# A change to a kernel

A Trainium2 kernel in raw Bass. Each change is traced through the code before it is run; then its result is given, and at the end why.

## The inputs

From the reference program:

~~~python
D_MODEL = 1024
BATCH = 1
SEQ = 512
DEPTH = 1
CHUNK = 64
BAND_PREV = 8
BAND = (BAND_PREV + 1) * CHUNK
REL_CLIP = 256
N_REL = REL_CLIP + CHUNK
W_A = D_MODEL // 2
HEAD_A = 64
H_A = W_A // HEAD_A
W_B = D_MODEL // 2
HEAD_B = 64
H_B = W_B // HEAD_B
DECAY_LORA = 64
A_LORA = 64
GATE_LORA = 128
D_FF = 4 * D_MODEL
ATT_COLS = 3 * W_A
RWKV_COLS = 3 * W_B + DECAY_LORA + A_LORA + GATE_LORA
GATE_COLS = 2 * D_MODEL
IN_COLS = ATT_COLS + RWKV_COLS + GATE_COLS
RMS_EPS = 1e-6
GN_EPS = HEAD_B * 1e-5
NEG_INF = -1e30
DEPTH_2 = 2
N_EVEN = (DEPTH_2 + 1) // 2
N_ODD = DEPTH_2 // 2
MIX_WIDTH = D_MODEL
HALF = MIX_WIDTH // 2
ML_HEADS = 4
ML_HD = HALF // ML_HEADS
ML_CHUNK = 64
FOX_HEADS = 8
FOX_HD = HALF // FOX_HEADS
FOX_QBLOCK = 128
SSM_HEADDIM = 64
SSM_HEADS = HALF // SSM_HEADDIM
SSM_GROUPS = 2
SSM_HPG = SSM_HEADS // SSM_GROUPS
SSM_STATE = 128
SSM_CONV = 4
SSM_CHUNK = 128
SSM_CONV_CH = HALF + 2 * SSM_GROUPS * SSM_STATE
POOL_WINDOWS = (2, 4, 8, 16)
FFN_CONV = 3
def setup_inputs(seed=0):
    out = dict(first_inputs(seed))
    for name, value in second_inputs(seed + 1).items():
        if name != "x":
            out[name + "_2"] = value
    return out
def setup_inputs(seed=0):
    import zlib
    import numpy as np
    out = dict(_drawn_inputs(seed))
    spreads = {}
    factors = {'ev_ml_norm_2': 8.0,
     'od_conv_b_2': 8.0,
     'od_d_skip_2': 8.0,
     'od_ssm_norm_2': 8.0,
     'od_pool_b_2': 8.0,
     'od_pool_scale_2': 2.824,
     'ffn_conv_b_2': 6.562}
    for name, (base, spread) in spreads.items():
        noise = np.random.default_rng([zlib.crc32(name.encode()), seed]).standard_normal(out[name].shape)
        drawn = base * np.exp(spread * noise) if base else spread * noise
        out[name] = __import__('jax').numpy.asarray(drawn.astype(out[name].dtype))
    for name, factor in factors.items():
        out[name] = (out[name] * factor).astype(out[name].dtype)
    return out
~~~

## The kernel

This version passes the check below. Parts that the changes do not touch are left out, as marked.

~~~python
from contextlib import ExitStack
import numpy as np
import concourse.bass as bass
from concourse import mybir
F32 = mybir.dt.float32
F32R = mybir.dt.float32r
BF16 = mybir.dt.bfloat16
I32 = mybir.dt.int32
ALU = mybir.AluOpType
ACT = mybir.ActivationFunctionType
AX_X = mybir.AxisListType.X
P = 128
# ... lines 13 to 15 left out
KD = D // P
# ... lines 17 to 27 left out
RMS_EPS = 1e-6
LN_EPS = 1e-5
GN_EPS = HD * 1e-5
# ... lines 31 to 60 left out
def merge_order():
    order = [("gate", 0)]
# ... lines 63 to 67 left out
    at, out = 0, {}
# ... lines 69 to 74 left out
        self.sem, self.base = sem, 0
    def at(self, n):
        return self.base + n
# ... lines 78 to 81 left out
        self.sem, self.n = sem, 0
# ... lines 83 to 88 left out
class Weights:
    def __init__(self, raw, split, landed, high_done, low_done, unit_used, source, n_units):
        self.raw, self.split, self.landed, self.source, self.n_units = raw, split, landed, source, n_units
        self.high_done, self.low_done, self.unit_used = high_done, low_done, unit_used
        self.block, self.loaded, self.highs, self.lows, self.used = 0, 0, 0, 0, 0
# ... lines 94 to 110 left out
    def load(self, sp, upto=None):
# ... lines 112 to 117 left out
    def round_high(self, act, scalar, upto=None):
        while self.highs < (self.ahead() if upto is None else min(self.ahead(), upto)):
# ... lines 120 to 123 left out
            scalar.activation(self.split[:, u % SPLIT, 0, :], self.raw[:, u % RING, :],
                              ACT.Copy).then_inc(self.high_done, 1)
# ... lines 126 to 134 left out
class Before:
    def __init__(self, pe, act, dve, pool, high, ready, counts, order=tuple(range(KD)), among=None):
        self.order, self.among = order, among or {}
        self.pe, self.act, self.dve, self.pool, self.counts = pe, act, dve, pool, counts
        self.high, self.ready = high, ready
    def count(self, signal):
        return sum(n for sig, n in self.counts if sig is signal)
    def close(self):
        for signal, n in self.counts:
            signal.close(n)
def network(nc, x_t, vectors, constants, rel_rev, stream, bias_line, bias_rows, gate_rows, out_t):
    n_units = stream.shape[0]
    ctx = ExitStack()
    with ctx:
# ... lines 149 to 182 left out
        ps = ctx.enter_context(nc.psum_tensor("ps", [P, 8, T], F32))
        def v(name, i=0, n=1, rows=P):
            a = vec_cols[name][0] + i
            return vec[0:rows, a:a + n]
# ... lines 187 to 192 left out
        dve_chain = Chain(sem("dve_chain"))
# ... lines 194 to 222 left out
        norm_pe = Signal(sem("norm_pe"))
        norm_act = Signal(sem("norm_act"))
        norm_dve = Signal(sem("norm_dve"))
        norm_pool = Signal(sem("norm_pool"))
        norm_high = Signal(sem("norm_high"))
        norm_low = Signal(sem("norm_low"))
        norm_low2 = Signal(sem("norm_low2"))
        side_pe, side_act, side_dve = Signal(sem("side_pe")), Signal(sem("side_act")), Signal(sem("side_dve"))
        V, S, TE, G = nc.vector, nc.scalar, nc.tensor, nc.gpsimd
        def bank(b, a=0, n=T, rows=slice(0, P)):
            return ps[rows, b, a:a + n]
# ... lines 234 to 237 left out
        def split_product(pe, out, n_k, rhs, signal, n, ready=None, shift=None):
            for k in range(n_k):
                if ready is not None:
                    ready(pe, k)
                high, low = wts.take(pe)
                last = k == n_k - 1
# ... lines 244 to 250 left out
        def first_products(pe, rhs, before):
# ... lines 252 to 254 left out
            def high_part(m, i):
# ... lines 256 to 258 left out
                high, low = weights(m, k)
                TE.matmul(bank(m), high, rhs(0, k), start=(i == 0), stop=False)
                TE.matmul(bank(m), low, rhs(0, k), start=False, stop=False)
            def low_part(m, i):
                k = before.order[i]
                high, _ = weights(m, k)
# ... lines 265 to 274 left out
            for m in range(AT_FIRST):
                for i in range(UNIT - APART, UNIT):
                    if m == 0:
                        before.high(pe, before.order[i])
                    high_part(m, i)
                    if m == 0:
                        before.ready(pe, before.order[i])
# ... lines 282 to 285 left out
        def product(pe, n_tiles, n_k, rhs, read, before=None, beside=None, prior=None, late=None):
# ... lines 287 to 299 left out
        def narrow_halves(pe, name, n):
            for k in range(0, KD, 2):
                for h in range(2):
                    ins = TE.matmul(bank(4, rows=half(h)), v(name, n * (k + h), HD), xt(k + h), start=(k == 0),
                                    stop=(k == KD - 2))
            ins.then_inc(side_pe.sem, 1)
        def weight_programs(block, act=True, before=None):
            u0 = wts.lows
            @block.sync
            def _(sp):
                wts.load(sp)
            @block.gpsimd
            def _(pool):
                if before is not None:
                    wts.subtract_low(pool, G, u0 + 1)
                    before.pool(pool)
                wts.subtract_low(pool, G)
            if act:
                @block.scalar
                def _(a):
                    wts.round_high(a, S)
# ... lines 321 to 324 left out
        def xt(t):
            return x[:, t, :]
        def wt(a):
            return lambda t: w[:, a + t, :]
        SQ_SUM, X_SUM, SQ, NEG_MEAN = 46, 47, 48, 45
        LAST_SQ = SQ + (KD - 1) % 2
        FACTOR, MEAN, SUMS, SPREAD_MEAN = 7, 6, 5, 4
# ... lines 332 to 334 left out
        def column_sums(pe, b, a, tiles):
            for i in range(NT):
                for j, tile in enumerate(tiles):
                    ins = TE.matmul(bank(b, a + i, 1), tile[:, tok(0, i)], one, start=(j == 0),
                                    stop=(j == len(tiles) - 1))
            ins.then_inc(norm_pe.sem, 1)
        def spread_columns(pe, b, at):
            for i in range(NT):
                ins = TE.matmul(bank(b, i * P, P), col[:, at + i:at + i + 1].to_broadcast([P, P]), ident,
                                start=True, stop=True)
            ins.then_inc(norm_pe.sem, 1)
        def factor_pe(pe, squares, dve_n=1):
            column_sums(pe, SUMS, 4, squares)
            pe.wait_ge(norm_dve.sem, norm_dve.at(dve_n))
            spread_columns(pe, FACTOR, 8)
        def factor_act(act, n_pe, eps, mean_of=D):
            act.wait_ge(norm_pe.sem, norm_pe.at(n_pe))
            S.activation(col[:, 8:12], bank(SUMS, 4, 4), ACT.Sqrt, scale=1.0 / mean_of,
                         bias=eps_of[eps]).then_inc(norm_act.sem, 1)
        def factor_dve(dve, n_act):
            dve.wait_ge(norm_act.sem, norm_act.at(n_act))
            V.reciprocal(col[:, 8:12], col[:, 8:12]).then_inc(norm_dve.sem, 1)
        def root_after_linear(act, eps, n_dve):
            act.wait_ge(norm_dve.sem, norm_dve.at(n_dve))
            S.activation(col[:, 8:12], col[:, 4:8], ACT.Sqrt, bias=eps_of[eps]).then_inc(norm_act.sem, 1)
        def squares_after_linear(pe):
            pe.wait_ge(norm_dve.sem, norm_dve.at(0))
            column_sums(pe, SUMS, 4, (w[:, SQ_SUM, :],))
            keep_clock(0, 3)
            pe.wait_ge(norm_act.sem, norm_act.at(0))
            column_sums(pe, FACTOR, 4, (w[:, LAST_SQ, :],))
            keep_clock(0, 4)
            pe.wait_ge(norm_dve.sem, norm_dve.at(2))
            spread_columns(pe, FACTOR, 8)
            keep_clock(0, 9)
        def mean_square_dve(dve):
            square = col[:, 4:8]
            dve.wait_ge(norm_pe.sem, norm_pe.at(1))
            dve_chain.link(dve, V.tensor_scalar(square, bank(SUMS, 4, 4), 1.0 / D, None, ALU.mult))
            dve.wait_ge(norm_pe.sem, norm_pe.at(2))
# ... lines 375 to 387 stand in the diff
            eng.tensor_tensor(xs[:, 1, t, :], src, xs[:, 0, t, :].bitcast(F32), ALU.subtract).then_inc(sig.sem, 1)
        def high_scaled(pe, t):
            pe.wait_ge(norm_high.sem, norm_high.at(t + 1))
        def add_normed(y0, gain):
            def scaled(t):
                return V.scalar_tensor_tensor(w[:, y0 + t, :], w[:, y0 + t, :], v(gain, t), bank(FACTOR), ALU.mult,
                                              ALU.mult)
            def added(t):
                V.tensor_tensor(xt(t), xt(t), w[:, y0 + t, :], ALU.add).then_inc(norm_dve.sem, 1)
            return scaled, added
        def post_mix_pre_ffn():
            scaled, added = add_normed(0, "post_mix_g")
            def act(a):
                root_after_linear(a, RMS_EPS, 1)
                for t in range(KD):
                    a.wait_ge(norm_dve.sem, norm_dve.at(t + 3))
                    S.activation(xs[:, 0, t, :], xt(t), ACT.Identity, scale=v("pre_ffn_g", t)).then_inc(norm_high.sem, 1)
                    S.activation(w[:, FFN_SQUARES + t, :] if t else bank(FFN_SUM), xt(t), ACT.Square
                                 ).then_inc(norm_act.sem, 1)
            def dve(d):
                mean_square_dve(d)
                d.wait_ge(norm_pe.sem, norm_pe.at(3))
                marks = []
                for t in range(KD + 2):
                    if t < KD:
                        marks.append(dve_chain.mark(scaled(t)))
# ... lines 414 to 417 left out
                    if t >= 2:
                        d.wait_ge(norm_high.sem, norm_high.at(t - 1))
                        V.scalar_tensor_tensor(xs[:, 1, t - 2, :], xt(t - 2), v("pre_ffn_g", t - 2),
                                               xs[:, 0, t - 2, :].bitcast(F32), ALU.mult, ALU.subtract
                                               ).then_inc(norm_low.sem, 1)
            return Before(pe=squares_after_linear, act=act, dve=dve, pool=nothing, high=high_scaled,
                          ready=lambda p, t: p.wait_ge(norm_low.sem, norm_low.at(t + 1)),
                          counts=((norm_pe, 3), (norm_act, KD + 1), (norm_dve, KD + 2), (norm_high, KD),
                                  (norm_low, KD)))
        def post_ffn():
            scaled, added = add_normed(36, "post_ffn_g")
            def act(a):
                root_after_linear(a, RMS_EPS, 1)
                for t in range(KD):
                    a.wait_ge(norm_dve.sem, norm_dve.at(t + 3))
                    S.activation(xs[:, 0, t, :], xt(t), ACT.Copy).then_inc(norm_high.sem, 1)
            def dve(d):
                mean_square_dve(d)
                d.wait_ge(norm_pe.sem, norm_pe.at(3))
                in_pairs(d, scaled, added, alone=0)
            def pool(p):
                for t in range(KD):
                    p.wait_ge(norm_high.sem, norm_high.at(t + 1))
                    subtract_low(G, xt(t), t, norm_low2)
# ... lines 442 to 448 stand in the diff
                column_sums(p, SPREAD_MEAN, 4, (w[:, X_SUM, :],))
                p.wait_ge(tile_read.sem, tile_read.at(0))
                column_sums(p, MEAN, 4, (xt(KD - 1),))
                p.wait_ge(norm_dve.sem, norm_dve.at(0))
                column_sums(p, SUMS, 4, (w[:, SQ_SUM, :],))
                p.wait_ge(norm_act.sem, norm_act.at(0))
                column_sums(p, FACTOR, 4, (w[:, LAST_SQ, :],))
                p.wait_ge(norm_dve.sem, norm_dve.at(1))
                spread_columns(p, SPREAD_MEAN, 0)
# ... lines 458 to 469 stand in the diff
                    S.activation(xt(t), xt(t), ACT.Identity, bias=b).then_inc(norm_act.sem, 1)
            def dve(d):
                mean, var = col[:, 0:4], col[:, 4:8]
                early, mean_again, var_again = col[:, 12:16], bank(MEAN, 8, 4), bank(MEAN, 12, 4)
                d.wait_ge(norm_pe.sem, norm_pe.at(1))
                dve_chain.link(d, V.tensor_scalar(early, bank(SPREAD_MEAN, 4, 4), -1.0 / D, None, ALU.mult))
                d.wait_ge(norm_pe.sem, norm_pe.at(2))
                dve_chain.link(d, V.scalar_tensor_tensor(mean_again, bank(MEAN, 4, 4), -1.0 / D, early, ALU.mult,
                                                         ALU.add))
                V.tensor_copy(mean, mean_again).then_inc(norm_dve.sem, 1)
                d.wait_ge(norm_dve.sem, norm_dve.at(1))
                dve_chain.link(d, V.scalar_tensor_tensor(var, mean_again, 1.0, mean, ALU.mult, ALU.mult))
                d.wait_ge(norm_pe.sem, norm_pe.at(3))
                dve_chain.link(d, V.scalar_tensor_tensor(var, bank(SUMS, 4, 4), 1.0 / D, var, ALU.mult, ALU.subtract))
                d.wait_ge(norm_pe.sem, norm_pe.at(4))
                dve_chain.link(d, V.scalar_tensor_tensor(var_again, bank(FACTOR, 4, 4), 1.0 / D, var, ALU.mult, ALU.add))
                V.tensor_scalar(var, var_again, 0.0, None, ALU.max).then_inc(norm_dve.sem, 1)
                factor_dve(d, 1)
# ... lines 488 to 507 stand in the diff
            return ssm_split[:, half, k, :] if k < 4 else pool_split[:, half, k - 4, :]
        def ssm_norm():
            def sums(p):
                p.wait_ge(norm_dve.sem, norm_dve.at(1))
                p.wait_ge(norm_act.sem, norm_act.at(4))
                column_sums(p, SUMS, 4, (w[:, SQS, :], w[:, SQS + 3, :]))
            def spread(p):
                p.wait_ge(norm_dve.sem, norm_dve.at(2))
                spread_columns(p, FACTOR, 8)
            def act(a):
                for t in (2, 3):
                    a.wait_ge(dve_out2.sem, dve_out2.at(t + 1))
                    S.activation(w[:, SQS + t, :], w[:, YS + t, :], ACT.Square).then_inc(norm_act.sem, 1)
                factor_act(a, 1, LN_EPS, mean_of=HALF)
                for t in range(4):
                    a.wait_ge(norm_dve.sem, norm_dve.at(t + 3))
                    S.activation(ssm_split[:, 0, t, :], w[:, YS + t, :], ACT.Copy).then_inc(norm_high.sem, 1)
            def dve(d):
                def low(t):
                    d.wait_ge(norm_high.sem, norm_high.at(t + 5))
                    V.tensor_tensor(ssm_split[:, 1, t, :], w[:, YS + t, :], ssm_split[:, 0, t, :].bitcast(F32),
                                    ALU.subtract).then_inc(norm_low.sem, 1)
                d.wait_ge(norm_act.sem, norm_act.at(3))
                V.tensor_tensor(w[:, SQS, :], w[:, SQS, :], w[:, SQS + 2, :], ALU.add).then_inc(norm_dve.sem, 1)
                factor_dve(d, 5)
                d.wait_ge(norm_pe.sem, norm_pe.at(2))
                for t in range(5):
                    if t < 4:
                        V.scalar_tensor_tensor(w[:, YS + t, :], w[:, YS + t, :], v("ssm_norm", t), bank(FACTOR),
# ... lines 537 to 539 left out
            def high_ready(p, t):
                p.wait_ge(norm_high.sem, norm_high.at(t + 5 if t < 4 else t - 3))
            def ready(p, t):
                if t < 4:
                    p.wait_ge(norm_low.sem, norm_low.at(t + 1))
                else:
                    p.wait_ge(norm_low2.sem, norm_low2.at(t - 3))
            return Before(pe=nothing, act=act, dve=dve, pool=nothing, high=high_ready, ready=ready,
                          order=(4, 5, 6, 7, 0, 1, 2, 3), among={2: sums, 3: spread},
                          counts=((norm_pe, 2), (norm_act, 5), (norm_dve, 6), (norm_high, KD), (norm_low, 4),
                                  (norm_low2, 4), (dve_out2, 4)))
# ... lines 551 to 553 left out
        def split_rows(dve, rows, n, tile, j, rest, rounded, done=None):
            left, part = w[0:n, rest, :], w[0:n, rounded, 0:256].bitcast(BF16)
            src = rows
            for k in range(3):
                dve_chain.link(dve, V.tensor_copy(part, src))
                ins = V.tensor_copy(row_parts(tile, j)[32 * k:32 * k + n], part)
                if k == 2 and done is not None:
                    ins.then_inc(done.sem, 1)
                    continue
# ... lines 563 to 570 left out
            def _(sp):
                def load_x(i):
                    sp.dma_start(x[:, 2 * i:2 * i + 2, :], x_t[2 * i * P:(2 * i + 2) * P].rearrange(
                        "(k p) t -> p k t", p=P)).then_inc(x_landed[i], 16)
                sp.dma_start(vec[:, 0:KD], vectors[:, 0:KD]).then_inc(gain_landed, 16)
                wts.load(sp, 1)
                load_x(0)
                sp.dma_start(w[0:HEADS, 0, 0:BAND_BIAS], rel_rev).then_inc(bias_landed, 16)
                load_x(1)
                wts.load(sp, 2)
                load_x(2)
                wts.load(sp, RING)
                load_x(3)
                sp.dma_start(con[:, :], constants).then_inc(con_landed, 16)
            @block.vector
            def _(dve):
                V.memset(ones[:, :], 1.0).then_inc(ones_made, 1)
                V.memset(one_head[:, :], 0.0)
                dve_chain.link(dve, V.memset(w[0:HEADS, 1:3, :], 0.0))
        YB, YA = 0, 4
        Q1 = 8
        def stage_qkv():
# ... lines 593 to 598 left out
            def _(pe):
                def part(m, first):
                    for k in range(first, first + HALF_K):
                        high, low = (wts.split[:, m, h, k * P:(k + 1) * P] for h in range(2))
                        if m == 0:
                            pe.wait_ge(norm_high.sem, norm_high.at(k + 1))
# ... lines 605 to 632 left out
            def _(sp):
                wts.load(sp, RING + 1)
                sp.wait_ge(dve_out.sem, dve_out.at(1))
                sp.dma_start(bias_line, line[:, 0:DIAG_PAD]).then_inc(dma_out.sem, 16)
                sp.dma_start(vec[:, KD:], vectors[:, KD:]).then_inc(vec_landed, 16)
                sp.wait_ge(dma_out.sem, dma_out.at(16))
                line_of = bass.AP(bias_line.tensor, bias_line.offset, [[DIAG_PAD, HEADS], [0, P], [1, DIAG_PAD]])
                sp.dma_start(bias_rows.rearrange("h (p n) -> h p n", p=P)[:, :, 0:DIAG_PAD], line_of).then_inc(dma_out.sem, 16)
                wts.load(sp, 2 * RING + 1)
                sp.wait_ge(dma_out.sem, dma_out.at(32))
                diagonals = bass.AP(bias_rows.tensor, bias_rows.offset + P,
                                    [[DIAG_PAD, P], [P * (DIAG_PAD + 1), HEADS], [1, T]])
                sp.dma_start(w[:, 20:28, :], diagonals).then_inc(dma_out.sem, 16)
                wts.load(sp)
            @block.gpsimd
            def _(pool):
                wts.subtract_low(pool, G, 2 * SPLIT)
                for t in range(KD):
                    wts.subtract_low(pool, G, t + 2 * SPLIT)
                    pool.wait_ge(norm_high.sem, norm_high.at(KD + t + 1))
                    subtract_low(G, w[:, SPARE[t % 2], :], t, norm_low2)
                wts.subtract_low(pool, G)
            @block.scalar
            def _(act):
                def high(t):
                    act.wait_ge(x_landed[t // 2], 16)
                    S.activation(raw_split[:, 0, t, :], xt(t), ACT.Identity,
                                 scale=v("pre_mix_g", t)).then_inc(norm_high.sem, 1)
                def square(t):
                    S.activation(w[:, SQS[t], :], xt(t), ACT.Square).then_inc(norm_act.sem, 1)
# ... lines 663 to 677 left out
                for m in range(AT_FIRST, N):
                    wts.round_high(act, S, m + SPLIT)
                    t = m - AT_FIRST
                    if t < KD:
                        act.wait_ge(norm_dve.sem, norm_dve.at(t + 3))
                        S.activation(xs[:, 0, t, :], w[:, SPARE[t % 2], :], ACT.Copy).then_inc(norm_high.sem, 1)
            @block.vector
            def _(dve):
                def low(t):
                    dve.wait_ge(norm_high.sem, norm_high.at(t + 1))
# ... lines 688 to 690 left out
                def add_square(t):
                    dve.wait_ge(norm_act.sem, norm_act.at(t + 1))
                    return V.tensor_tensor(squares, squares, w[:, SQS[t], :], ALU.add)
                def normed(t):
                    if t >= 2:
                        dve.wait_ge(norm_low2.sem, norm_low2.at(t - 1))
# ... lines 697 to 721 left out
                dve.wait_ge(norm_pe.sem, norm_pe.at(2))
# ... lines 723 to 746 left out
        def stage_band():
# ... lines 748 to 770 left out
            def _(pe):
# ... lines 772 to 812 left out
                def dense(first, last):
                    for b, k in steps[first:last]:
# ... lines 815 to 823 left out
                        high, low = wts.take(pe)
# ... lines 825 to 830 left out
                pe.wait_ge(norm_low2.sem, norm_low2.at(0))
# ... lines 832 to 891 left out
            def _(act):
# ... lines 893 to 899 left out
                def copy(p):
                    if p >= 2:
                        act.wait_ge(pe_out2.sem, pe_out2.at(p - 1))
                    for hh in range(2):
                        act.wait_ge(pe_out.sem, pe_out.at(2 * p + hh + 1))
                        S.activation(pt[p % 2][hh][:, 0:width(p)], bank(TURN + hh, 0, width(p)),
                                     ACT.Copy).then_inc(act_out2.sem, 1)
# ... lines 907 to 917 left out
            def _(sp):
                for b, (kind, m) in enumerate(BAND_BESIDE):
                    if kind == "gate":
                        wts.load(sp, u0 + m + 2 + RING)
                        sp.wait_ge(tile_read.sem, tile_read.at(b + 1))
                        sp.dma_start(gate_rows[m], w[:, STAGED + m % 4, :]).then_inc(spilled[m % 4], 16)
                wts.load(sp)
            @block.gpsimd
            def _(pool):
                wts.subtract_low(pool, G)
# ... lines 928 to 942 left out
        def stage_rwkv_in():
# ... lines 944 to 991 left out
            def rates_act(act, t):
# ... lines 993 to 1000 left out
                S.activation(w[:, BO + t, :], w[:, AA + t, :], ACT.Identity, scale=v("k_a", t),
                             bias=one_less_ka[:, t:t + 1]).then_inc(act_out2.sem, 1)
# ... lines 1003 to 1092 left out
            def _(pe):
                pe.wait_ge(tile_read.sem, tile_read.at(0))
                product(pe, 14, KD, of(xs), dve_out, beside=beside_pe)
            weight_programs(block, act=False)
            @block.scalar
            def _(act):
                act.wait_ge(dve_out2.sem, dve_out2.at(1))
                for n, m in enumerate(RWKV_ORDER):
                    wts.round_high(act, S, u0 + n + SPLIT)
                    beside_act(act, n)
                    act.wait_ge(tile_ready.sem, tile_ready.at(n + 1))
                    if n >= 2:
                        act.wait_ge(dve_out.sem, dve_out.at(n - 1))
                    S.activation(pads[n % 2][:, 1:T + 1], bank(n % 4), ACT.Copy)
                    S.activation(bank(n % 4), bank(n % 4), ACT.Identity,
                                 scale=one_less_mu[:, m:m + 1]).then_inc(read_act.sem, 1)
            @block.vector
            def _(dve):
                for s in range(4):
                    dve.wait_ge(spilled[s], 16 * len(range(s, len(EARLY_GATES), 4)))
                V.tensor_scalar(one_less_mu, v("shift_mu", 0, 14), -1.0, 1.0, ALU.mult, ALU.add)
                V.tensor_scalar(one_less_ka, v("k_a", 0, 4), -1.0, 1.0, ALU.mult, ALU.add)
                V.memset(pads[0][:, 0:1], 0.0)
                V.memset(pads[1][:, 0:1], 0.0).then_inc(dve_out2.sem, 1)
                dve.wait_ge(dve_out2.sem, dve_out2.at(1))
                for n, m in enumerate(RWKV_ORDER):
                    mixed = w[:, m if m < 4 else m + 4, :]
                    dve.wait_ge(read_act.sem, read_act.at(n + 1))
                    V.scalar_tensor_tensor(mixed, pads[n % 2][:, 0:T], v("shift_mu", m), bank(n % 4), ALU.mult,
                                           ALU.add).then_inc(dve_out.sem, 1)
                    dve.wait_ge(dve_out.sem, dve_out.at(n + 1))
                    beside_dve(dve, n)
# ... lines 1125 to 1140 left out
        def stage_rwkv_chunks():
# ... lines 1142 to 1322 left out
            def _(dve):
# ... lines 1324 to 1367 left out
                def next_state(g, ch):
                    zt = state(g)
                    at = 32 + 8 * g + ch
                    after = col[:, at:at + 5:4].unsqueeze(2).to_broadcast([P, 2, HD])
# ... lines 1372 to 1465 left out
        def stage_merge():
# ... lines 1467 to 1470 left out
            order = [(kind, m, j) for kind, m in merge_order() for j in range(2)
# ... lines 1472 to 1509 left out
            def _(pe):
                norm_mean(pe)
                for n, (kind, m, j) in enumerate(order):
                    if n in between:
                        between[n](pe)
                    if m >= 2 and kind == "gate":
                        pe.wait_ge(read_act.sem, read_act.at(2 * (m - 2) + j + 1))
                    elif m >= 2:
                        pe.wait_ge(dve_out.sem, dve_out.at(2 * (m - 2) + j + 1))
                    src = (KD, of(xs)) if kind == "gate" else (KH, part((4, 0)[j]))
                    split_product(pe, bank_of(kind, m, j), *src, tile_ready, n + 1)
# ... lines 1521 to 1525 left out
            def _(sp):
                for n, (m, j) in enumerate(EARLY_GATES):
                    wts.load(sp, u0 + unit_of["projection", m - 2, 0] + 1 + RING)
                    sp.wait_ge(dve_out.sem, dve_out.at(2 * (m - 2) + 2))
                    sp.wait_ge(spilled[n % 4], 16 * (n // 4 + 1))
                    slot = 2 * (m % 2) + j
                    sp.dma_start(w[:, GA + slot, :], gate_rows[n]).then_inc(gate_landed[slot], 16)
                wts.load(sp)
            @block.gpsimd
            def _(pool):
                wts.subtract_low(pool, G)
# ... lines 1537 to 1740 left out
        def stage_relu2_up(before=None, prior=None):
            n_tiles = FF1 // 2
            RL, SQ = 32, 34
# ... lines 1744 to 1753 left out
            def _(pe):
                def factor_spread(p, m):
                    if m == AT_FIRST:
                        p.wait_ge(side_dve.sem, side_dve.at(2))
                        for i in range(NT):
                            ins = TE.matmul(bank(MEAN, i * P, P), col[:, 8 + i:9 + i].to_broadcast([P, P]), ident,
                                            start=True, stop=True)
                        ins.then_inc(side_pe.sem, 1)
                if before is None:
                    product(pe, n_tiles, KD, of(xs), tile_read, prior=prior)
                else:
                    product(pe, n_tiles, KD, of(xs), tile_read, before, factor_spread, late=factor_sums)
            weight_programs(block, act=False, before=before)
            @block.scalar
            def _(act):
                if before is not None:
                    wts.round_high(act, S, u0 + SPLIT)
                    before.act(act)
                    wts.round_high(act, S, u0 + AT_FIRST + SPLIT)
                    act.wait_ge(side_pe.sem, side_pe.at(1))
                    S.activation(col[:, 8:12], bank(SUMS, 0, 4), ACT.Sqrt, scale=1.0 / D,
                                 bias=eps_of[RMS_EPS]).then_inc(side_act.sem, 1)
                for m in range(n_tiles):
                    wts.round_high(act, S, u0 + m + SPLIT)
                    act.wait_ge(tile_read.sem, tile_read.at(m + 1))
                    if m >= 2:
                        act.wait_ge(low_out.sem, low_out.at(m - 1))
                    S.activation(w[:, SQ + m % 2, :], w[:, RL + m % 2, :], ACT.Square).then_inc(act_out.sem, 1)
                    act.wait_ge(act_out.sem, act_out.at(m + 1))
                    S.activation(hidden1[:, 0, m, :], w[:, SQ + m % 2, :], ACT.Copy).then_inc(high_out.sem, 1)
# ... lines 1784 to 1815 left out
        ROWS = 28
        ML_PARTS, FORGET_PARTS = ROWS + 4, ROWS + 5
# ... lines 1818 to 1821 left out
        def stage_even_in():
# ... lines 1823 to 1852 left out
            def gates_dve(dve, m):
# ... lines 1854 to 1876 left out
                elif m in (7, 9, 12, 13):
                    n, first, tile, j = {7: (8, ROWS + 2, FORGET_PARTS, 0), 9: (8, ROWS + 3, FORGET_PARTS, 1),
# ... lines 1879 to 1887 left out
            def _(pe):
                before.pe(pe)
                first_products(pe, of(xs), before)
                gates_pe(pe, 1)
                for n, (kind, m) in enumerate(EVEN_FIRST):
                    if n < AT_FIRST:
                        continue
                    if n >= 4:
                        pe.wait_ge(read_act.sem, read_act.at(n - 3))
                    if kind == "tile":
                        split_product(pe, bank(n % 4), KD, of(xs), tile_ready, n + 1)
                    else:
                        turn_token(24, m, n % 4).then_inc(tile_ready.sem, 1)
                    gates_pe(pe, n)
            weight_programs(block, act=False, before=before)
            @block.vector
            def _(dve):
                before.dve(dve)
                for n in range(n_jobs):
                    gates_dve(dve, n)
            @block.scalar
            def _(act):
                wts.round_high(act, S, u0 + SPLIT)
                before.act(act)
                tiles = 0
                for n, (kind, m) in enumerate(EVEN_FIRST):
                    wts.round_high(act, S, u0 + tiles + SPLIT)
                    gates_act(act, n)
                    act.wait_ge(tile_ready.sem, tile_ready.at(n + 1))
                    if kind == "turn":
                        ins = S.activation(w[:, 40 + m, :], bank(n % 4), ACT.Copy)
                    elif m // 4 == 4:
                        act.wait_ge(side_dve.sem, side_dve.at(1))
                        ins = S.activation(w[:, m, :], bank(n % 4), ACT.Identity, scale=EVEN_SCALE[4],
                                           bias=scaled_bias[:, m - 16:m - 15])
                    else:
                        ins = S.activation(w[:, m, :], bank(n % 4), ACT.Identity, bias=v("ev_b", m))
                    ins.then_inc(read_act.sem, 1)
                    tiles += kind == "tile"
                wts.round_high(act, S, u0 + tiles + SPLIT - 1)
# ... lines 1928 to 1936 left out
        def stage_even_mix():
# ... lines 1938 to 1954 left out
            def ml_steps(n):
                first = pair_steps(n_pairs - 1)
# ... lines 1957 to 1981 left out
            def _(pe):
# ... lines 1983 to 2064 left out
                def dense(first, last):
                    for b, k in steps[first:last]:
# ... lines 2067 to 2078 left out
                        high, low = wts.take(pe)
# ... lines 2080 to 2234 left out
            def _(act):
                def pair_exps(p):
                    if p >= 2:
                        act.wait_ge(pe_out.sem, pe_out.at(2 * p - 2))
                    for hh in range(2):
                        at = 2 * p + hh
                        act.wait_ge(dve_out.sem, dve_out.at(at + 1))
                        S.activation(forget_e[p % 2][hh][:, 0:width(p)], bank(SCORE + hh, 0, width(p)), ACT.Exp,
                                     bias=negs[:, at:at + 1], accum_out=sums[:, at:at + 1]).then_inc(act_out.sem, 1)
# ... lines 2244 to 2250 left out
                def exps(n):
# ... lines 2252 to 2254 left out
                    S.activation(e[n % 2][:, 0:width(n)], bank(SCORE + n % 2, 0, width(n)), ACT.Exp,
                                 bias=negs[:, n:n + 1]).then_inc(act_out.sem, 1)
# ... lines 2257 to 2264 left out
                def squares(i):
                    act.wait_ge(centre_out.sem, centre_out.at(2 * i + 2))
                    for hd in range(ML_HEADS):
                        at = i * ML_HEADS + hd
                        ins = S.activation(w[:, SQUARES, own(hd)], divided[i % 2][:, own(hd)], ACT.Square,
                                           scale=sums[:, at:at + 1], accum_out=col[:, 8 + hd:9 + hd])
                    ins.then_inc(var_out.sem, 1)
                def root(i):
                    act.wait_ge(var_out.sem, var_out.at(i + 1))
                    S.activation(col[:, 12:12 + ML_HEADS], col[:, 8:8 + ML_HEADS], ACT.Sqrt, scale=1.0 / P,
                                 bias=eps_of[LN_EPS]).then_inc(side_act.sem, 1)
# ... lines 2276 to 2292 left out
                for n in range(n_ml):
# ... lines 2294 to 2308 left out
                    if n == FREE:
                        act.wait_ge(tile_read.sem, tile_read.at(GATES_DONE))
                        for t in range(KH):
                            S.activation(w[:, 12 + t, :], w[:, 12 + t, :], ACT.Sigmoid).then_inc(norm_act.sem, 1)
# ... lines 2313 to 2319 left out
            def _(sp):
                wts.load(sp)
            @block.gpsimd
            def _(pool):
                def forget_lows(i):
                    pool.wait_ge(norm_high.sem, norm_high.at(i + 1))
                    pool.wait_ge(tile_read.sem, tile_read.at(TURNS_DONE))
                    G.tensor_tensor(forget_low[:, :, own(i)], w[:, HF2:HF2 + KH, own(i)],
                                    forget_high[:, :, own(i)].bitcast(F32), ALU.subtract).then_inc(norm_low2.sem, 1)
                for p in range(n_pairs):
                    wts.subtract_low(pool, G, u0 + units_by(pair_steps(p, 1)) + SPLIT)
                    for i in {10: (0, 1), 13: (2,)}.get(p, ()):
                        forget_lows(i)
                wts.subtract_low(pool, G, u0 + units_by(ml_steps(0)) + SPLIT)
                forget_lows(NT - 1)
                wts.subtract_low(pool, G)
# ... lines 2336 to 2355 left out
        def stage_conv_ffn_up(layer):
# ... lines 2357 to 2360 left out
            def _(pe):
                product(pe, 2 * FF2, KD, of(xs), tile_read, before)
# ... lines 2363 to 2367 left out
            def _(act):
                def gate(j):
# ... lines 2370 to 2373 left out
                    S.activation(hidden2[:, 0, j, :], w[:, y0 + 2 * j % 4, :], ACT.Copy).then_inc(high_out.sem, 1)
                wts.round_high(act, S, u0 + SPLIT)
                before.act(act)
                for m in range(2 * FF2):
# ... lines 2378 to 2381 left out
                    S.activation(w[:, y0 + m % 4, :], bank(m % 4), ACT.Identity, scale=taps(m)[2],
                                 bias=v("ffn_b", layer * 44 + (m % 2) * FF2 + m // 2)).then_inc(act_out.sem, 1)
# ... lines 2384 to 2420 left out
        def stage_odd_in():
# ... lines 2422 to 2452 left out
            def dt_act(act, m):
                if m == 4:
# ... lines 2455 to 2457 left out
                    S.activation(tmp, tmp, ACT.Ln, bias=ones[0:8, 0:1]).then_inc(side_act.sem, 1)
# ... lines 2459 to 2508 left out
            def pool_out(act, g):
                act.wait_ge(pe_out.sem, pe_out.at(g + 1))
                S.activation(w[:, PO + g, :], bank(4 + g), ACT.Identity, scale=v("pool_scale", g),
                             bias=pool_bias[:, g:g + 1]).then_inc(read_act.sem, 1)
            @block.tensor
            def _(pe):
                product(pe, 16, KD, of(xs), tile_read, before, dt_pe)
            weight_programs(block, act=False, before=before)
            @block.scalar
            def _(act):
# ... lines 2519 to 2535 left out
                for n, m in enumerate(ODD_ORDER):
# ... lines 2537 to 2539 left out
                    if m >= 12:
                        if n >= 2:
                            act.wait_ge(tile_read.sem, tile_read.at(n - 1))
                        S.activation(padded[0][:, 16:16 + T], bank(n % 4), ACT.Copy).then_inc(act_out.sem, 1)
                    elif m >= 4:
                        S.activation(w[:, m, :], bank(n % 4), ACT.Identity, scale=v("conv_w", 24 + m - 4),
                                     bias=v("conv_b", m - 4)).then_inc(act_out.sem, 1)
# ... lines 2547 to 2605 left out
        def stage_ssd():
# ... lines 2607 to 2654 left out
            def _(pool):
                for t in range(4):
                    pool.wait_ge(norm_high.sem, norm_high.at(t + 1))
                    G.tensor_tensor(pool_split[:, 1, t, :], w[:, PO + t, :], pool_split[:, 0, t, :].bitcast(F32),
                                    ALU.subtract).then_inc(norm_low2.sem, 1)
            @block.scalar
            def _(act):
                for p, (g, j, pr) in enumerate(items):
# ... lines 2663 to 2674 left out
                    if 0 <= t < 4:
                        S.activation(pool_split[:, 0, t, :], w[:, PO + t, :], ACT.Copy).then_inc(norm_high.sem, 1)
                    t = p - SQUARE_AT
                    if 0 <= t < 2:
                        act.wait_ge(dve_out2.sem, dve_out2.at(t + 1))
                        S.activation(w[:, SQS + t, :], w[:, YS + t, :], ACT.Square).then_inc(norm_act.sem, 1)
            @block.vector
            def _(dve):
# ... lines 2683 to 2689 left out
                for p, (g, j, pr) in enumerate(items):
# ... lines 2691 to 2701 left out
                    if p == ADD_AT:
                        dve.wait_ge(norm_act.sem, norm_act.at(2))
                        dve_chain.link(dve, V.tensor_tensor(w[:, SQS, :], w[:, SQS, :], w[:, SQS + 1, :], ALU.add))
                dve.wait_ge(pe_out.sem, pe_out.at(n_items))
                skipped(2)
                skipped(3)
                gated(2)
                gated(3)
            tile_ready.close(2 * n_items)
            pe_out.close(n_items)
            act_out.close(2 * n_items)
# ... lines 2713 to 2719 stand in the diff
            @block.scalar
            def _(act):
                last.act(act)
# ... lines 2723 to 2732 stand in the diff
            dma_out.close(16 * KD)
        steps = [
            ("inputs", stage_inputs),
            ("qkv", stage_qkv),
            ("band", stage_band),
            ("rwkv_in", stage_rwkv_in),
            ("rwkv_chunks", stage_rwkv_chunks),
            ("merge", stage_merge),
            ("w_out", lambda: stage_linear(KD, of(merged_split), "copy", wt(0), sums="squares", prior=read_act)),
# ... lines 2742 to 2747 left out
            ("even_out", lambda: stage_linear(KH, mlstm_half, "residual", sums="both", scaled=True,
# ... lines 2749 to 2757 left out
            ("last", stage_last),
# ... lines 2759 to 2766 left out
def weight_stream(a):
# ... lines 2768 to 2781 left out
    def ffn(layer):
        up = blocks(a["ffn_w_up_2"][layer]).reshape(2, FF2, KD, P, P).transpose(1, 0, 2, 3, 4)
        return [up.reshape(-1, P, P), blocks(a["ffn_w_down_2"][layer])]
# ... lines 2785 to 2794 left out
        at, k = cols[name]
# ... lines 2796 to 2834 left out
        at, k = cols[name]
# ... lines 2836 to 2873 left out
~~~

## The check

Each version is built for the chip and then run in the instruction-level simulator with its race detector on. The run must end, and the outputs must be finite and agree with the reference within bounds. A version can fail by a data race, a semaphore race, a deadlock, NaN or inf, wrong values, a read of memory that it has not written, or a refusal by the build. The simulator fills memory that was never written with NaN and refuses most reads of bytes that still belong to an earlier tile.

## Change 1, to the kernel above

~~~diff
--- before.py
+++ after.py
@@ -375,13 +375,13 @@
             V.scalar_tensor_tensor(square, bank(FACTOR, 4, 4), 1.0 / D, square, ALU.mult, ALU.add
                                    ).then_inc(norm_dve.sem, 1)
             factor_dve(dve, 1)
-        def in_pairs(dve, first, second, alone=None):
+        def in_pairs(dve, first, second, alone=None, n=KD):
             marks = []
-            for t in range(KD + 1):
-                if t < KD:
+            for t in range(n + 1):
+                if t < n:
                     marks.append(dve_chain.mark(first(t)))
                 for k in (t - 1, t):
-                    if 0 <= k < KD and (k == t) == (k == alone):
+                    if 0 <= k < n and (k == t) == (k == alone):
                         dve.wait_ge(dve_chain.sem, marks[k])
                         second(k)
         def subtract_low(eng, src, t, sig):
@@ -442,7 +442,10 @@
             return Before(pe=squares_after_linear, act=act, dve=dve, pool=pool, high=high_scaled,
                           ready=lambda p, t: p.wait_ge(norm_low2.sem, norm_low2.at(t + 1)),
                           counts=((norm_pe, 3), (norm_act, 1), (norm_dve, KD + 2), (norm_high, KD), (norm_low2, KD)))
-        def layer_norm(name, layer, split=True, lead=0):
+        def layer_norm(name, layer, split=True, lead=0, pooled=()):
+            by_dve = [t for t in range(KD) if t not in pooled]
+            order = [0, 1, 5, 2, 6, 3, 4, 7] if pooled else range(KD)
+            mean_copy, factor_copy = w[:, X_SUM, :], w[:, SQ_SUM, :]
             def pe(p):
                 keep_clock(SPREAD_MEAN, lead)
                 p.wait_ge(norm_dve.sem, norm_dve.at(-1))
@@ -458,12 +461,24 @@
                 keep_clock(0, 1)
                 p.wait_ge(norm_dve.sem, norm_dve.at(3))
                 spread_columns(p, FACTOR, 8)
+                if pooled:
+                    spread_columns(p, MEAN, 8)
                 if split:
                     keep_clock(0, 7)
             def act(a):
                 root_after_linear(a, LN_EPS, 2)
-                for t in range(KD):
+                if pooled:
+                    a.wait_ge(norm_pe.sem, norm_pe.at(5))
+                    S.activation(mean_copy, bank(SPREAD_MEAN), ACT.Copy).then_inc(norm_high.sem, 1)
+                    a.wait_ge(norm_pe.sem, norm_pe.at(7))
+                    S.activation(factor_copy, bank(MEAN), ACT.Copy).then_inc(norm_high.sem, 1)
+                for t in order:
                     b = v(name + "_b", KD * layer + t)
+                    if t in pooled:
+                        a.wait_ge(norm_low2.sem, norm_low2.at(POOL_SCALED[t]))
+                        S.activation(xt(t), xt(t), ACT.Identity, scale=v(name + "_g", KD * layer + t),
+                                     bias=b).then_inc(norm_act.sem, 1)
+                        continue
                     a.wait_ge(norm_dve.sem, norm_dve.at(t + 4))
                     if split:
                         S.activation(xs[:, 0, t, :], xt(t), ACT.Identity, bias=b).then_inc(norm_high.sem, 1)
@@ -488,20 +503,39 @@
                 def centred(t):
                     if t == 0:
                         d.wait_ge(norm_pe.sem, norm_pe.at(5))
+                        if pooled:
+                            d.wait_ge(norm_high.sem, norm_high.at(1))
                     return V.tensor_tensor(xt(t), xt(t), bank(SPREAD_MEAN), ALU.add)
                 def scaled(t):
                     if t == 0:
                         d.wait_ge(norm_pe.sem, norm_pe.at(6))
                     V.scalar_tensor_tensor(xt(t), xt(t), v(name + "_g", KD * layer + t), bank(FACTOR), ALU.mult,
                                            ALU.mult).then_inc(norm_dve.sem, 1)
-                in_pairs(d, centred, scaled)
+                in_pairs(d, centred, scaled, n=len(by_dve))
+            POOL_SCALED = {5: 3, 6: 4, 7: 6}
+            def pool_norm(p):
+                def centred(t):
+                    G.tensor_tensor(xt(t), xt(t), mean_copy, ALU.add).then_inc(norm_low2.sem, 1)
+                def scaled(t, after):
+                    p.wait_ge(norm_low2.sem, norm_low2.at(after))
+                    G.tensor_tensor(xt(t), xt(t), factor_copy, ALU.mult).then_inc(norm_low2.sem, 1)
+                p.wait_ge(norm_high.sem, norm_high.at(1))
+                centred(5)
+                centred(6)
+                p.wait_ge(norm_high.sem, norm_high.at(2))
+                scaled(5, 1)
+                scaled(6, 2)
+                centred(7)
+                scaled(7, 5)
             def pool(p):
                 for t in range(KD):
                     p.wait_ge(norm_act.sem, norm_act.at(t + 2))
                     p.wait_ge(norm_high.sem, norm_high.at(t + 1))
                     subtract_low(G, xt(t), t, norm_low2)
-            counts = ((norm_pe, 6), (norm_act, 1 + KD), (norm_dve, 3 + KD))
-            return Before(pe=pe, act=act, dve=dve, pool=pool, high=high_scaled,
+            counts = ((norm_pe, 7 if pooled else 6), (norm_act, 1 + KD), (norm_dve, 3 + len(by_dve)))
+            if pooled:
+                counts += ((norm_high, 2), (norm_low2, 2 * len(pooled)))
+            return Before(pe=pe, act=act, dve=dve, pool=pool_norm if pooled else pool, high=high_scaled,
                           ready=lambda p, t: p.wait_ge(norm_low2.sem, norm_low2.at(t + 1)),
                           counts=counts + ((norm_high, KD), (norm_low2, KD)) if split else counts)
         def odd_half(half, k):
@@ -2713,7 +2747,7 @@
             dve_out.close(2 * n_items)
             side_dve.close(4)
         def stage_last():
-            last = layer_norm("ln2", 1, split=False)
+            last = layer_norm("ln2", 1, split=False, pooled=(5, 6, 7))
             @block.tensor
             def _(pe):
                 last.pe(pe)
@@ -2723,10 +2757,13 @@
             @block.vector
             def _(dve):
                 last.dve(dve)
+            @block.gpsimd
+            def _(pool):
+                last.pool(pool)
             @block.sync
             def _(sp):
-                for t in range(KD):
-                    sp.wait_ge(norm_act.sem, norm_act.at(t + 2))
+                for n, t in enumerate((0, 1, 5, 2, 6, 3, 4, 7)):
+                    sp.wait_ge(norm_act.sem, norm_act.at(n + 2))
                     sp.dma_start(out_t[t * P:(t + 1) * P], x[:, t, :]).then_inc(dma_out.sem, 16)
                 sp.wait_ge(dma_out.sem, dma_out.at(16 * KD))
             last.close()
~~~

### Trace

1. The diff, in order.
- `in_pairs` gets `n=KD`; both bounds use it.
- `layer_norm` gets `pooled`, `by_dve`, `order`, and `mean_copy`/`factor_copy` in w slots 47 and 46.
- `pe` adds a spread of col 8:12 into bank MEAN (6).
- `act` adds two PSUM copies that increment norm_high, a new tile order, and a scale-and-bias path for pooled tiles that waits on norm_low2.
- DVE `centred` adds a norm_high wait, and its pair loop shrinks to 5 tiles.
- `pool_norm` is new: GpSimd works on x tiles 5, 6, 7 and increments norm_low2.
- The counts change; `stage_last` gets a gpsimd program, and its output DMAs follow the new order.

2. Does `in_pairs` still cover each tile once? With `alone=None`, the test `(k == t) == (k == alone)` holds only for k = t-1. For n=5: t=0 marks tile 0 and runs no second. t=3 marks tile 3, then waits on marks[2] and runs second(2). t=5 marks nothing and runs second(4). `post_ffn` passes no n and keeps 8. `by_dve` is [0..4], so using `t` directly as the tile index is right.

3. PE increments. Four column sums give norm_pe 1 to 4. The spread of SPREAD_MEAN gives 5, FACTOR 6 and the new MEAN spread 7. Each helper increments only on its last matmul. The waits `at(5)`, `at(6)`, `at(7)` match, and the count is 7.

4. Is bank 6 free when the new spread writes all 512 columns? DVE keeps `mean_again` (8:12) and `var_again` (12:16) there. Their last reader is `V.tensor_scalar(var, var_again, 0.0, ...)`, which raises norm_dve to 2. `tensor_copy(mean, mean_again)` raised it to 1. The other read of `mean_again` is chain-linked. PE passes `p.wait_ge(norm_dve.sem, norm_dve.at(3))` before either late spread, and 3 is the reciprocal, behind ACT's root and norm_dve 2. DVE names bank 6 nowhere after that, so PE is alone in it until ACT reads at 7. Each matmul has `start=True`, which clears bits but not data, and nothing accumulates across the four column blocks. They survive, as the Trainium skill's PSUM page states for `first_mm`.

5. Could ACT and DVE meet in bank 4? That page says two engines' reads of one bank and quadrant collide as well. ACT reads `bank(SPREAD_MEAN)` after norm_pe 5, and DVE's first `centred` would read it from the same count. The added `d.wait_ge(norm_high.sem, norm_high.at(1))` holds DVE until the ACT copy completes. Bank 7 is read by DVE in `scaled` from norm_pe 6, while ACT takes its copy from bank 6 and PE writes bank 6. That is why a second spread exists: ACT's factor copy and DVE's `scaled` share no bank.

6. Are slots 47 and 46 free to overwrite? X_SUM is read by PE for norm_pe 1 and SQ_SUM for norm_pe 3. ACT writes slot 47 after 5 and slot 46 after 7. Matmuls complete in program order, so those reads are over. Their earlier producer on DVE was ordered by PE's `norm_dve.at(-1)` and `at(0)` waits, and the later counts carry that to ACT. The producing stage's body is left out, so only those waits can be cited for it.

7. May Pool modify x tiles 5 to 7? It starts after norm_high 1, which follows norm_pe 5. Before issuing that spread PE waited `tile_read.at(0)`, `norm_dve.at(0)` and `norm_act.at(0)`, the ends of the residual write, the sums and the squares. PE's own read of `xt(KD - 1)` is norm_pe 2. DVE now touches only tiles 0 to 4. The first Pool write is ordered behind every printed reader.

8. Pool counts by hand: centred(5) gives 1, centred(6) 2. After norm_high 2, scaled(5,1) gives 3 and scaled(6,2) gives 4. centred(7) gives 5; scaled(7,5) gives 6. `POOL_SCALED = {5: 3, 6: 4, 7: 6}` agrees. Could centred(6)'s increment satisfy the wait for centred(5)? The skill describes strict FIFO per Q7 core, and an instruction completes only when all eight are done. Core k finishes 5 before starting 6, so counts arrive in order. Each read after write has its own wait, and elementwise work stays on one partition. The operands are SBUF only, legal for GpSimd.

9. ACT and the arithmetic. Root makes norm_act 1; the eight outputs in the order 0,1,5,2,6,3,4,7 make 2 to 9. DVE tiles wait norm_dve t+4: tile 0 needs 4, tile 4 needs 8, and DVE gives 3+5=8. For tile 5 the input is (x - mean)·factor, since col 0:4 holds the negated mean. ACTIVATE computes scale·x + bias, so g and b apply as before. Scale and bias are both [P,1] columns from `vec`, as `conv_w`/`conv_b` are used elsewhere.

10. Does sync read the right tile? `for n, t in enumerate((0, 1, 5, 2, 6, 3, 4, 7))` waits norm_act n+2. n=0 gives tile 0 at 2, n=2 tile 5 at 4, and n=7 tile 7 at 9. This matches ACT's list, and only ACT increments the signal here. The total stays 16·8.

11. Can the waits form a cycle? ACT: root (needs DVE 2), copy (PE 5), copy (PE 7). PE 5 needs DVE 1; PE 7 needs DVE 3, which needs only root. DVE then waits norm_high 1, already behind root in ACT's queue. Pool needs norm_high 1 and 2. ACT's tile 5 needs Pool 3, which depends on nothing later in ACT. No edge returns.

12. Closing and names. With `split=False` the conditional returns `counts`, which includes norm_high 2 and norm_low2 6. `POOL_SCALED` is assigned before `act` is called. Other `layer_norm` callers get `range(KD)`, the old `pool`, 6 and 3+8, exactly as before. `stage_last` had no gpsimd body among the printed lines.

13. Weighing it: no fault followed from any step. The riskiest new access is ACT's read of bank 4 beside DVE's `centred`, closed by the added norm_high wait. Next is the full write of bank 6, closed by PE's wait for norm_dve 3. The remaining doubt is the unprinted end of the preceding stage. The forecast is a pass.

Verdict before the run: it passes the check (chance of passing: 90 in 100).

### Result

The version passed the check. It also gave the right result on a Trainium2 chip.

## Why change 1 passed

A near version failed with a data race:

~~~text
PsumBankConflict: PSUM bank conflict (core 0): Activation READ(ps) and the earlier DVE READ(ps) both use PSUM bank 4, partitions 0-31, and nothing orders them: the earlier instruction is DVE instruction #1556 and engine Activation is only synchronized with DVE instructions through #1553.
Prior Instruction I-19443 : DVE TensorTensor out=[dt.float32@x_set+512:[[4096, 128], [1, 512]]] in=[dt.float32@x_set+512:[[4096, 128], [1, 512]], dt.float32@ps_set+2048:[[4096, 128], [1, 512]]] op=AluOpType.add  update:S[dve_chain]++1
[cut]
~~~

From that version to this one:

~~~diff
--- before.py
+++ after.py
@@ -462,4 +462,6 @@
                 p.wait_ge(norm_dve.sem, norm_dve.at(3))
                 spread_columns(p, FACTOR, 8)
+                if pooled:
+                    spread_columns(p, MEAN, 8)
                 if split:
                     keep_clock(0, 7)
@@ -469,6 +471,6 @@
                     a.wait_ge(norm_pe.sem, norm_pe.at(5))
                     S.activation(mean_copy, bank(SPREAD_MEAN), ACT.Copy).then_inc(norm_high.sem, 1)
-                    a.wait_ge(norm_pe.sem, norm_pe.at(6))
-                    S.activation(factor_copy, bank(FACTOR), ACT.Copy).then_inc(norm_high.sem, 1)
+                    a.wait_ge(norm_pe.sem, norm_pe.at(7))
+                    S.activation(factor_copy, bank(MEAN), ACT.Copy).then_inc(norm_high.sem, 1)
                 for t in order:
                     b = v(name + "_b", KD * layer + t)
@@ -502,4 +504,6 @@
                     if t == 0:
                         d.wait_ge(norm_pe.sem, norm_pe.at(5))
+                        if pooled:
+                            d.wait_ge(norm_high.sem, norm_high.at(1))
                     return V.tensor_tensor(xt(t), xt(t), bank(SPREAD_MEAN), ALU.add)
                 def scaled(t):
@@ -529,5 +533,5 @@
                     p.wait_ge(norm_high.sem, norm_high.at(t + 1))
                     subtract_low(G, xt(t), t, norm_low2)
-            counts = ((norm_pe, 6), (norm_act, 1 + KD), (norm_dve, 3 + len(by_dve)))
+            counts = ((norm_pe, 7 if pooled else 6), (norm_act, 1 + KD), (norm_dve, 3 + len(by_dve)))
             if pooled:
                 counts += ((norm_high, 2), (norm_low2, 2 * len(pooled)))
~~~

The riskiest place is PSUM bank 4. After norm_pe 5, ACT's `S.activation(mean_copy, bank(SPREAD_MEAN), ACT.Copy)` and DVE's `centred` both read it. The Trainium skill's PSUM page counts reads against reads as a collision, so something must order the two engines. In this version `d.wait_ge(norm_high.sem, norm_high.at(1))` holds DVE until that copy completes.

The near version lacks that wait, and its message shows the pair. The DVE read is a TensorTensor add at `x_set+512`, which is tile 1 of `centred`, with `ps_set+2048`, which is bank 4. The other access is an Activation READ of bank 4, ordered behind DVE only through #1553, not #1556. The printed part of the message does not give the Activation instruction's id, but the copy is the only Activation read of bank 4 in the printed `layer_norm`. It follows the root, which waits for norm_dve 2, and DVE issues only the reciprocal and `centred(0)` between that `tensor_scalar` and `centred(1)`, which fits #1553 and #1556.

Bank 7 had the same shape: ACT copied `bank(FACTOR)` from norm_pe 6 while DVE's `scaled` read it from the same count. The second spread into MEAN, the copy from `bank(MEAN)` after norm_pe 7 and the count of 7 separate them. No message reports the bank 7 pair. Bank 6 is free by then, because PE passed norm_dve 3, which follows DVE's last use of `var_again`.

The trace in hindsight. The forecast was right. Step 5 decided it: it found both pairs and the lines that part them, and the near run confirms bank 4. Recounted: norm_pe 7, norm_act 9, norm_dve 8, norm_high 2, norm_low2 6, and POOL_SCALED 3, 4, 6 all agree. Step 6 rested partly on the left-out producer of slots 46 and 47, and step 13 kept the unprinted end of the preceding stage as a doubt. The simulator pass settles both for the checker, and the chip run gave the right result.

To carry over. When a copy on a second engine is added for a PSUM bank that another engine already reads from the same semaphore count, check for a wait between the two reads or a separate bank for each, since unordered reads of one bank and quadrant collide too.
